# Layer-norm statistics moved partly to ScalarE and GpSimd in the output projection and down passes, and a staging choice for the first gate/up weights

A Trainium2 kernel in Tile, reviewed for correctness before it was run.

## The reference

~~~python
import math
import jax, jax.numpy as jnp
from jax import lax
import numpy as np
D_MODEL = 1024
BATCH = 1
SEQ = 1024
DEPTH = 2
DEC_BATCH = 1
DEC_SEQ = 64
PAST_LEN = 256
CHUNK = 64
Q_BLOCK = 128
N_MEM = 256
MEM_HEADS = 4
MEM_HD = 64
MEM_W = MEM_HEADS * MEM_HD
MIX_W = D_MODEL - MEM_W
RET_HEADS = 6
RET_HD = MIX_W // RET_HEADS
RET_THETA = 10000.0
DIFF_HEADS = 6
DIFF_HD = MIX_W // (2 * DIFF_HEADS)
ROPE_THETA = 500000.0
ROT_DIM = DIFF_HD // 4
D_FF = -(-8 * D_MODEL // (3 * 256)) * 256
ALPHA = (2 * DEPTH) ** 0.25
BETA = (8 * DEPTH) ** -0.25
N_RET = (DEPTH + 1) // 2
N_DIFF = DEPTH // 2
LN_EPS = 1e-5
NEG_INF = -1e30
kernel_name = "chunk_causal_retention_diffattn_memory_encoder_step"
def _lambda_init(layer_idx):
    return 0.8 - 0.6 * math.exp(-0.3 * layer_idx)
def _layer_norm(x, g, b):
    xf = x.astype(jnp.float32)
    mu = jnp.mean(xf, axis=-1, keepdims=True)
    var = jnp.mean(jnp.square(xf - mu), axis=-1, keepdims=True)
    return ((xf - mu) * lax.rsqrt(var + LN_EPS) * g.astype(jnp.float32) + b.astype(jnp.float32)).astype(x.dtype)
def _post_norm(x, y, g, b):
    return _layer_norm(ALPHA * x + y, g, b)
def _rope(x, pos, rot_dim, theta):
    half = rot_dim // 2
    inv_freq = jnp.exp(-math.log(theta) * jnp.arange(half, dtype=jnp.float32) * 2.0 / rot_dim)
    ang = pos.astype(jnp.float32)[:, None] * inv_freq[None, :]
    bshape = (pos.shape[0],) + (1,) * (x.ndim - 3) + (half,)
    cos = jnp.cos(ang).reshape(bshape)
    sin = jnp.sin(ang).reshape(bshape)
    xf = x.astype(jnp.float32)
    x1 = xf[..., :half]
    x2 = xf[..., half:rot_dim]
    out = jnp.concatenate([x1 * cos - x2 * sin, x1 * sin + x2 * cos, xf[..., rot_dim:]], axis=-1)
    return out.astype(x.dtype)
def _memory_attention(mq, mem_k, mem_v):
    B, S = mq.shape[:2]
    s = jnp.einsum('bshd,bmhd->bhsm', mq, mem_k).astype(jnp.float32) * MEM_HD ** -0.5
    p = jax.nn.softmax(s, axis=-1)
    o = jnp.einsum('bhsm,bmhd->bshd', p, mem_v.astype(jnp.float32))
    return o.reshape(B, S, MEM_W)
def _retention_scan(q, k, v, r0):
    B, S, H, DK = q.shape
    DV = v.shape[-1]
    cl = min(S, CHUNK)
    nc = S // cl
    log_g = jnp.log(1.0 - jnp.exp2(-5.0 - jnp.arange(H, dtype=jnp.float32)))
    idx = jnp.arange(cl, dtype=jnp.float32)
    decay_in = jnp.exp(jnp.abs(idx[:, None] - idx[None, :])[None] * log_g[:, None, None])
    xi = jnp.exp((idx + 1.0)[:, None] * log_g[None, :])
    zeta = jnp.exp((cl - 1.0 - idx)[:, None] * log_g[None, :])
    g_chunk = jnp.exp(cl * log_g)
    def to_chunks(t):
        return t.reshape(B, nc, cl, H, t.shape[-1]).transpose(1, 0, 2, 3, 4)
    def step(r, qkv):
        qc, kc, vc = qkv
        inner = jnp.einsum('bihd,bjhd->bhij', qc, kc) * decay_in
        o = (jnp.einsum('bhij,bjhe->bihe', inner, vc)
             + jnp.einsum('bihd,bhde->bihe', qc, r) * xi[None, :, :, None])
        r = g_chunk[None, :, None, None] * r + jnp.einsum('bjhd,bjhe,jh->bhde', kc, vc, zeta)
        return r, o
    r, o = lax.scan(step, r0, (to_chunks(q), to_chunks(k), to_chunks(v)))
    return o.transpose(1, 0, 2, 3, 4).reshape(B, S, H, DV), r
def _retention_mixer(x, pos, r0, mem_k, mem_v, w_in, gn_g):
    B, S, _ = x.shape
    proj = x @ w_in
    q, k, v, g, mq = jnp.split(proj, [MIX_W, 2 * MIX_W, 3 * MIX_W, 4 * MIX_W], axis=-1)
    q = _rope(q.reshape(B, S, RET_HEADS, RET_HD), pos, RET_HD, RET_THETA).astype(jnp.float32)
    k = _rope(k.reshape(B, S, RET_HEADS, RET_HD), pos, RET_HD, RET_THETA).astype(jnp.float32) * RET_HD ** -0.5
    v = v.reshape(B, S, RET_HEADS, RET_HD).astype(jnp.float32)
    o, r_new = _retention_scan(q, k, v, r0.astype(jnp.float32))
    mu = jnp.mean(o, axis=-1, keepdims=True)
    var = jnp.mean(jnp.square(o - mu), axis=-1, keepdims=True)
    o = ((o - mu) * lax.rsqrt(var + LN_EPS)).reshape(B, S, MIX_W) * gn_g.astype(jnp.float32)
    o = o * jax.nn.silu(g.astype(jnp.float32))
    m = _memory_attention(mq.reshape(B, S, MEM_HEADS, MEM_HD), mem_k, mem_v)
    return jnp.concatenate([o, m], axis=-1).astype(x.dtype), r_new
def _diff_project(x, pos, w_in):
    B, S, _ = x.shape
    proj = x @ w_in
    q, k, v, mq = jnp.split(proj, [MIX_W, 2 * MIX_W, 3 * MIX_W], axis=-1)
    q = _rope(q.reshape(B, S, DIFF_HEADS, 2, DIFF_HD), pos, ROT_DIM, ROPE_THETA)
    k = _rope(k.reshape(B, S, DIFF_HEADS, 2, DIFF_HD), pos, ROT_DIM, ROPE_THETA)
    v = v.reshape(B, S, DIFF_HEADS, 2 * DIFF_HD)
    mq = mq.reshape(B, S, MEM_HEADS, MEM_HD)
    return q, k, v, mq
def _diff_lambda(lq1, lk1, lq2, lk2, lam_init):
    f = jnp.float32
    return (jnp.exp(jnp.sum(lq1.astype(f) * lk1.astype(f)))
            - jnp.exp(jnp.sum(lq2.astype(f) * lk2.astype(f))) + lam_init)
def _diff_weighted_values(s, lam, vf):
    p = jax.nn.softmax(s, axis=-1)
    a = p[:, :, 0] - lam * p[:, :, 1]
    return jnp.einsum('bhqk,bkhe->bqhe', a, vf)
def _diff_attention_prompt(q, k, v, lam):
    B, S = q.shape[:2]
    nb = S // Q_BLOCK
    qb = q.reshape(B, nb, Q_BLOCK, DIFF_HEADS, 2, DIFF_HD).transpose(1, 0, 2, 3, 4, 5)
    key_chunk = jnp.arange(S) // CHUNK
    vf = v.astype(jnp.float32)
    def block(args):
        q_blk, b_idx = args
        s = jnp.einsum('bqhcd,bkhcd->bhcqk', q_blk, k).astype(jnp.float32) * DIFF_HD ** -0.5
        q_chunk = (b_idx * Q_BLOCK + jnp.arange(Q_BLOCK)) // CHUNK
        mask = key_chunk[None, :] <= q_chunk[:, None]
        s = jnp.where(mask, s, NEG_INF)
        return _diff_weighted_values(s, lam, vf)
    o = lax.map(block, (qb, jnp.arange(nb)))
    return o.transpose(1, 0, 2, 3, 4).reshape(B, S, DIFF_HEADS, 2 * DIFF_HD)
def _diff_attention_sample(q, k_all, v_all, lam):
    s = jnp.einsum('bqhcd,bkhcd->bhcqk', q, k_all).astype(jnp.float32) * DIFF_HD ** -0.5
    return _diff_weighted_values(s, lam, v_all.astype(jnp.float32))
def _diff_head_norm(o, subln_g, lam_init):
    B, S = o.shape[:2]
    ms = jnp.mean(jnp.square(o), axis=-1, keepdims=True)
    o = o * lax.rsqrt(ms + LN_EPS) * subln_g.astype(jnp.float32) * (1.0 - lam_init)
    return o.reshape(B, S, MIX_W)
def _swiglu(x, w_gate, w_up, w_down):
    return (jax.nn.silu(x @ w_gate) * (x @ w_up)) @ w_down
def setup_inputs(seed: int = 0) -> dict:
    key = jax.random.key(seed)
    ks = jax.random.split(key, 32)
    f = jnp.float32
    def nrm(k, shape, scale):
        return jax.random.normal(k, shape, f) * scale
    d_is = D_MODEL ** -0.5
    ret_cols = 4 * MIX_W + MEM_W
    ret_col_scale = jnp.ones((ret_cols,), f).at[2 * MIX_W:3 * MIX_W].set(BETA)
    diff_cols = 3 * MIX_W + MEM_W
    diff_col_scale = jnp.ones((diff_cols,), f).at[2 * MIX_W:3 * MIX_W].set(BETA)
    mem_col_scale = jnp.ones((2 * MEM_W,), f).at[MEM_W:].set(BETA)
    return {
        "x_prompt": nrm(ks[0], (BATCH, SEQ, D_MODEL), 1.0),
        "x_sample": nrm(ks[1], (DEC_BATCH, DEC_SEQ, D_MODEL), 1.0),
        "mem_prompt": nrm(ks[2], (BATCH, N_MEM, D_MODEL), 1.0),
        "cache_ret_state": nrm(ks[3], (N_RET, DEC_BATCH, RET_HEADS, RET_HD, RET_HD), 0.5),
        "cache_diff_k": nrm(ks[4], (N_DIFF, DEC_BATCH, PAST_LEN, DIFF_HEADS, 2 * DIFF_HD), 1.0),
        "cache_diff_v": nrm(ks[5], (N_DIFF, DEC_BATCH, PAST_LEN, DIFF_HEADS, 2 * DIFF_HD), BETA),
        "cache_mem_k": nrm(ks[6], (DEPTH, DEC_BATCH, N_MEM, MEM_HEADS, MEM_HD), 1.0),
        "cache_mem_v": nrm(ks[7], (DEPTH, DEC_BATCH, N_MEM, MEM_HEADS, MEM_HD), BETA),
        "ret_w_in": nrm(ks[8], (N_RET, D_MODEL, ret_cols), d_is) * ret_col_scale,
        "ret_gn_g": 1.0 + nrm(ks[9], (N_RET, MIX_W), 0.02),
        "diff_w_in": nrm(ks[10], (N_DIFF, D_MODEL, diff_cols), d_is) * diff_col_scale,
        "diff_lambda_q1": nrm(ks[11], (N_DIFF, DIFF_HD), 0.1),
        "diff_lambda_k1": nrm(ks[12], (N_DIFF, DIFF_HD), 0.1),
        "diff_lambda_q2": nrm(ks[13], (N_DIFF, DIFF_HD), 0.1),
        "diff_lambda_k2": nrm(ks[14], (N_DIFF, DIFF_HD), 0.1),
        "diff_subln_g": 1.0 + nrm(ks[15], (N_DIFF, 2 * DIFF_HD), 0.02),
        "w_mem_kv": nrm(ks[16], (DEPTH, D_MODEL, 2 * MEM_W), d_is) * mem_col_scale,
        "w_o": nrm(ks[17], (DEPTH, D_MODEL, D_MODEL), d_is * BETA),
        "ln1_g": 1.0 + nrm(ks[18], (DEPTH, D_MODEL), 0.02),
        "ln1_b": nrm(ks[19], (DEPTH, D_MODEL), 0.02),
        "w_gate": nrm(ks[20], (DEPTH, D_MODEL, D_FF), d_is),
        "w_up": nrm(ks[21], (DEPTH, D_MODEL, D_FF), d_is),
        "w_down": nrm(ks[22], (DEPTH, D_FF, D_MODEL), D_FF ** -0.5 * BETA),
        "ln2_g": 1.0 + nrm(ks[23], (DEPTH, D_MODEL), 0.02),
        "ln2_b": nrm(ks[24], (DEPTH, D_MODEL), 0.02),
    }
def reference(x_prompt, x_sample, mem_prompt, cache_ret_state, cache_diff_k, cache_diff_v,
              cache_mem_k, cache_mem_v, ret_w_in, ret_gn_g, diff_w_in, diff_lambda_q1,
              diff_lambda_k1, diff_lambda_q2, diff_lambda_k2, diff_subln_g, w_mem_kv, w_o,
              ln1_g, ln1_b, w_gate, w_up, w_down, ln2_g, ln2_b):
    Bp, Sp, _ = x_prompt.shape
    Bs, Ss, _ = x_sample.shape
    pos_p = jnp.arange(Sp)
    pos_s = PAST_LEN + jnp.arange(Ss)
    xp, xs = x_prompt, x_sample
    ret_p, ret_s, dkp, dvp, dks, dvs, mkp, mvp = [], [], [], [], [], [], [], []
    for i in range(DEPTH):
        j = i // 2
        mk_p, mv_p = jnp.split(mem_prompt @ w_mem_kv[i], 2, axis=-1)
        mk_p = mk_p.reshape(Bp, N_MEM, MEM_HEADS, MEM_HD)
        mv_p = mv_p.reshape(Bp, N_MEM, MEM_HEADS, MEM_HD)
        mkp.append(mk_p)
        mvp.append(mv_p)
        mk_s, mv_s = cache_mem_k[i], cache_mem_v[i]
        if i % 2 == 0:
            r0 = jnp.zeros((Bp, RET_HEADS, RET_HD, RET_HD), jnp.float32)
            hp, rp = _retention_mixer(xp, pos_p, r0, mk_p, mv_p, ret_w_in[j], ret_gn_g[j])
            hs, rs = _retention_mixer(xs, pos_s, cache_ret_state[j], mk_s, mv_s, ret_w_in[j], ret_gn_g[j])
            ret_p.append(rp.astype(xp.dtype))
            ret_s.append(rs.astype(xs.dtype))
        else:
            lam_init = _lambda_init(i)
            lam = _diff_lambda(diff_lambda_q1[j], diff_lambda_k1[j], diff_lambda_q2[j], diff_lambda_k2[j], lam_init)
            q, k, v, mq = _diff_project(xp, pos_p, diff_w_in[j])
            o = _diff_attention_prompt(q, k, v, lam)
            hp = jnp.concatenate([_diff_head_norm(o, diff_subln_g[j], lam_init),
                                  _memory_attention(mq, mk_p, mv_p)], axis=-1).astype(xp.dtype)
            dkp.append(k.reshape(Bp, Sp, DIFF_HEADS, 2 * DIFF_HD))
            dvp.append(v)
            q, k, v, mq = _diff_project(xs, pos_s, diff_w_in[j])
            k_all = jnp.concatenate(
                [cache_diff_k[j].reshape(Bs, PAST_LEN, DIFF_HEADS, 2, DIFF_HD).astype(k.dtype), k], axis=1)
            v_all = jnp.concatenate([cache_diff_v[j].astype(v.dtype), v], axis=1)
            o = _diff_attention_sample(q, k_all, v_all, lam)
            hs = jnp.concatenate([_diff_head_norm(o, diff_subln_g[j], lam_init),
                                  _memory_attention(mq, mk_s, mv_s)], axis=-1).astype(xs.dtype)
            dks.append(k.reshape(Bs, Ss, DIFF_HEADS, 2 * DIFF_HD))
            dvs.append(v)
        xp = _post_norm(xp, hp @ w_o[i], ln1_g[i], ln1_b[i])
        xp = _post_norm(xp, _swiglu(xp, w_gate[i], w_up[i], w_down[i]), ln2_g[i], ln2_b[i])
        xs = _post_norm(xs, hs @ w_o[i], ln1_g[i], ln1_b[i])
        xs = _post_norm(xs, _swiglu(xs, w_gate[i], w_up[i], w_down[i]), ln2_g[i], ln2_b[i])
    return (xp, xs, jnp.stack(ret_p), jnp.stack(ret_s), jnp.stack(dkp), jnp.stack(dvp),
            jnp.stack(dks), jnp.stack(dvs), jnp.stack(mkp), jnp.stack(mvp))
_drawn_inputs = setup_inputs
def setup_inputs(seed=0):
    import zlib
    import numpy as np
    out = dict(_drawn_inputs(seed))
    spreads = {}
    factors = {'cache_mem_k': 5.433,
     'cache_mem_v': 4.255,
     'ret_gn_g': 8.0,
     'diff_lambda_k1': 4.916,
     'diff_lambda_q2': 4.841,
     'diff_lambda_k2': 7.26,
     'diff_subln_g': 8.0}
    for name, (base, spread) in spreads.items():
        noise = np.random.default_rng([zlib.crc32(name.encode()), seed]).standard_normal(out[name].shape)
        drawn = base * np.exp(spread * noise) if base else spread * noise
        out[name] = __import__('jax').numpy.asarray(drawn.astype(out[name].dtype))
    for name, factor in factors.items():
        out[name] = (out[name] * factor).astype(out[name].dtype)
    return out
~~~

## The kernel before

This version passed the check below.

Parts that the change does not touch are left out, as marked.

~~~python
import math
from collections import deque
import numpy as np
import concourse.bacc as _bacc
import concourse.bass as bass
import concourse.tile as tile
from concourse import mybir
from concourse.bass_utils import run_bass_kernel_spmd
from concourse.masks import make_identity
F32 = mybir.dt.float32
F32R = mybir.dt.float32r
AF = mybir.ActivationFunctionType
OP = mybir.AluOpType
AX = mybir.AxisListType
D = 1024
SEQ = 1024
SAMP = 64
NTOK = SEQ + SAMP
KT = D // 128
NM = 256
MH = 4
HEADS = 6
HD = 128
DHD = 64
MIX = HEADS * HD
PAST = 256
CHUNK = 64
DFF = 2816
NFF = DFF // 128
DEPTH = 2
ALPHA = (2 * DEPTH) ** 0.25
EPS = 1e-5
LAM_INIT = 0.8 - 0.6 * math.exp(-0.3)
NEG = -1e30
SETS = ((0, 2, 1, 3, 8), (4, 6, 5, 7))
GROUPS = ((0, 288), (576, 256))
COLS = (32, 160, 320, 448, 576, 704, 832, 960, 0)
PAIRS = ((0, 2), (1, 3), (4, 6), (5, 7))
FIRSTS = tuple(a for a, _ in PAIRS)
SECONDS = tuple(b for _, b in PAIRS)
ORDER = (1, 7, 6, 5, 4, 3, 2)
NF = NFF // 2
TAKES = {7: ((1, 0, True), (1, 1, True)), 1: ((0, 0, True),), 6: ((1, 0, False),),
         5: ((0, 1, True), (1, 1, False)), 4: ((1, 0, False),), 3: ((0, 1, False),), 2: ((0, 0, False),)}
TAIL = 5
def col(t):
    return COLS[t]
RING_WORDS = 8192
RING_GATE_UP = 7168
SPARE = 6
EXTRA = 6
SPACING = 700
FIRST = 6
LOWLAG = 3000
LNLAG = 2
XTLAG = 1
# ... lines 57 to 62 left out
STEP = {
# ... lines 64 to 69 left out
RAWS = 2
# ... lines 71 to 101 left out
class Weights:
# ... lines 103 to 140 left out
    def add_into(self, load):
# ... lines 142 to 144 left out
        return j
    def add_unit(self, cols, raws, src, x=None, after_split=None, after_low=None):
        u = len(self.units)
        self.units.append((cols, raws, src, after_split, after_low))
# ... lines 149 to 169 left out
    def emit_raw(self):
# ... lines 171 to 179 left out
        elif tag == "raw":
            raw = k.rawp.tile([128, 2, 512], F32, name=f"raw{j}", tag="raw", bufs=RAWS)
# ... lines 182 to 188 left out
    def raw_ok(self):
# ... lines 190 to 199 left out
        return before is None or before in self.released or self.next_low > self.raws[before][3]
    def free(self, u, lag):
        kind, at, before = self.place[u]
        if kind == "extra" and not self.x_ready:
            return False
        if u in self.wait_xt and not self.k.xt_free:
            return False
        return all(v in self.done_at and self.k.pe - self.done_at[v] >= lag for v in before)
    def storage(self, u):
# ... lines 209 to 221 left out
        return self.x_tiles[at]
    def need(self, raws, u):
        while self.next_raw <= max(raws):
            while not self.raw_ok():
# ... lines 226 to 236 left out
    def emit_split(self):
# ... lines 238 to 249 left out
        if after_split:
            after_split()
        if u + 1 in self.before_split and (k.xt_free or u + 1 not in self.wait_xt):
            self.prepare(u + 1)
    def emit_low(self):
# ... lines 255 to 290 left out
class Kern:
# ... lines 292 to 308 left out
    def s2(self, shape, dt=F32, name="s2"):
        self.cnt = getattr(self, "cnt", 0) + 1
        return self.s2p.tile(shape, dt, name=f"{name}_{self.cnt}", tag="s2", bufs=NS2)
    def t4(self, shape, dt=F32, name="t4"):
        self.cnt = getattr(self, "cnt", 0) + 1
        return self.t4p.tile(shape, dt, name=f"{name}_{self.cnt}", tag="t4", bufs=NT4)
    def h9(self, shape, dt=F32, name="h9"):
        self.cnt = getattr(self, "cnt", 0) + 1
        return self.h9p.tile(shape, dt, name=f"{name}_{self.cnt}", tag="h9", bufs=2)
    def sm(self, shape, tag, bufs, dt=F32):
        self.cnt = getattr(self, "cnt", 0) + 1
        return self.smp.tile(shape, dt, name=f"{tag}_{self.cnt}", tag=tag, bufs=bufs)
    def ps(self, shape, tag="A"):
        self.cnt = getattr(self, "cnt", 0) + 1
        return self.psp.tile(shape, F32, name=f"ps{tag}_{self.cnt}", tag=tag, bufs=2)
    def split_h(self, h, src):
        self.nc.scalar.activation(h, src, AF.Copy)
    def split_l(self, l, src, h):
        self.nc.vector.tensor_tensor(l, src, h.bitcast(F32), op=OP.subtract)
    def new_end(self, dt):
        self.cnt = getattr(self, "cnt", 0) + 1
        self.ring_end = self.ringp.tile([128, RING_WORDS - RING_GATE_UP], dt, name=f"ring_{self.cnt}", tag="end", bufs=1)
    def new_xt(self):
        self.cnt = getattr(self, "cnt", 0) + 1
        self.xt = [self.xtp.tile([128, KT // 2, 2, NTOK], F32R, name=f"XT{e}_{self.cnt}", tag="xt", bufs=2) for e in range(2)]
    def rows(self, k, part, c, n):
        return self.xt[k // 4][:, k % 4, part, c:c + n]
    def plan_weights(self):
        W = self.W
# ... lines 338 to 350 left out
        def layer(l):
# ... lines 352 to 359 left out
            for h in range(HEADS):
                for k in range(0, KT, 2):
# ... lines 362 to 364 left out
                    for e in range(2):
                        src = win[(k + e) * 128:(k + e + 1) * 128, :blocks * MIX]
                        src = src.rearrange("p (b n) -> p b n", b=blocks)[:, :, h * 128:(h + 1) * 128]
                        loads.append((lambda raw, e=e: raw[:, e, :blocks * 128].rearrange("p (b n) -> p b n", b=blocks), src))
                    b = W.add(loads, blocks * 128, extra)
                    for e in range(2):
                        self.u_head[l, h, k + e] = (b + e, 0)
            W.ptr = 0
            wo = i["w_o"][l]
            for g in range(len(SETS)):
                for half in range(2):
                    for k in range(0, KT, 2):
                        b = W.add([(lambda raw: raw,
                                    wo[k * 128:(k + 2) * 128, half * 512:(half + 1) * 512].rearrange("(u p) n -> p u n", p=128))])
                        for e in range(2):
                            self.u_wo[l, g, half, k + e] = (b + e, 0)
            W.ptr, W.limit = 0, RING_GATE_UP
            self.plan_gate_up(l)
            W.ptr, W.limit = 0, RING_WORDS
            self.plan_down(l)
            W.ptr = 0
        kv(0)
        kv(1)
        layer(0)
        layer(1)
    def plan_gate_up(self, l):
        W = self.W
        raws, sums = {}, {}
        def raw(name, ff, tag):
            src = self.i[name][l][:, ff * 128:(ff + 1) * 128].rearrange("(k p) n -> p k n", p=128)
            return W.add_raw([(lambda raw: raw.rearrange("p u (k n) -> p (u k) n", k=4), src)], tag)
        def part(ff, which, half):
            return W.raw[raws[ff][which]][:, half, :]
        def combine(ff):
            tt = self.nc.gpsimd.tensor_tensor
            s1, s2 = (self.s2([128, 512], name="sum") for _ in range(2))
            sums[ff] = s1, s2
            tt(s1, part(ff, 1, 0), part(ff, 1, 1), op=OP.add)
            tt(s2, s1, part(ff, 0, 0), op=OP.subtract)
            tt(part(ff, 1, 0), part(ff, 0, 0), part(ff, 1, 0), op=OP.subtract)
        def combine4(ff):
            self.nc.gpsimd.tensor_tensor(sums[ff][1], part(ff, 0, 1), sums[ff][1], op=OP.subtract)
        def first(ff):
            raws[ff] = raw("w_gate", ff, "raw"), raw("w_up", ff, "t4")
            g, u = raws[ff]
            self.u_p[l, ff, 1] = W.add_unit(512, [g, u], lambda: part(ff, 0, 0), after_split=lambda: combine(ff))
        def last(ff):
            g, u = raws[ff]
            self.u_p[l, ff, 3] = W.add_unit(512, [g], lambda: sums[ff][1])
            self.u_p[l, ff, 4] = W.add_unit(512, [u], lambda: part(ff, 1, 1))
        for ff in range(NFF + 1):
            if ff == 1:
                last(0)
            if ff < NFF:
                first(ff)
            if ff > 1:
                last(ff - 1)
            if ff < NFF:
                g, u = raws[ff]
                self.u_p[l, ff, 2] = W.add_unit(512, [g], lambda ff=ff: part(ff, 0, 1))
                self.u_p[l, ff, 6] = W.add_unit(512, [u], lambda ff=ff: sums[ff][1], after_low=lambda ff=ff: combine4(ff))
                self.u_p[l, ff, 7] = W.add_unit(512, [u], lambda ff=ff: part(ff, 1, 0))
                self.u_p[l, ff, 5] = W.add_unit(512, [u], lambda ff=ff: sums[ff][0])
    def chain(self, f):
        return self.room[0][:, f, :]
    def b11(self, f):
        return self.room[1][:, f, :]
    def spare(self, j):
        at = NF + 2 * (j % 3)
        return self.room[j // 3][:, at:at + 2, :]
    def plan_down(self, l):
        W = self.W
        w = self.i["w_down"][l]
        tt = self.nc.gpsimd.tensor_tensor
        def block(f, odd, half):
            return w[(2 * f + odd) * 128:(2 * f + odd + 1) * 128, half * 512:(half + 1) * 512]
# ... lines 441 to 444 left out
        def pairs(odd, half):
# ... lines 446 to 448 left out
            return out
        def unit(p, f, raws, src, before=None, **kw):
            u = self.u_d[l, p, f] = W.add_unit(512, raws, src, **kw)
            if before:
                W.before_split[u] = before
# ... lines 454 to 499 left out
        for p, odd, half in ((3, 1, 1), (2, 1, 0)):
            todo = pairs(odd, half)
            for f in range(NF):
                if f % 2 == 0:
                    j = W.add_raw(todo[f])
                unit(p, f, [j], lambda j=j, f=f: W.raw[j][:, f % 2, :])
    def ncol(self, t):
        return 128 if t < 8 else 64
    def transposed(self, t, src, halves):
        n = self.ncol(t)
        if halves:
            pts = [self.ps([128, 4, 128], tag) for tag in ("pj", "A")]
# ... lines 512 to 524 left out
    def put_xt(self, t, pt, half=None):
        n = self.ncol(t)
        if t == 8:
            ks = slice(0, KT) if half is None else slice(4 * half, 4 * half + 4)
# ... lines 529 to 540 left out
    def own_tiles(self, g):
        if g == 0:
            big = {p: self.h9([128, 2, 4, 288], F32R, f"T{p}") for p in (6, 7)}
            low = [self.t4([128, 3, 288], F32R, "T4") for _ in range(2)]
            last = self.t4([128, 2, 288], F32R, "T4k")
            return big, low, last
        return {p: [self.t4([128, 4, 256], F32R, f"T{p}") for _ in range(2)] for p in (6, 7, 4)}
    def own(self, p, g, part, k, cs):
        t = self.T[g]
# ... lines 550 to 561 left out
    def pair(self, ta, tb, X):
# ... lines 563 to 572 left out
        cs = slice(at, at + n)
        y12, y22, t1, t2, t4 = (self.s2([128, 512], name="opd")[:, :4 * n].rearrange("p (k n) -> p k n", k=4)
                                for _ in range(5))
        nc.scalar.activation(y12, pb[:, 0:4], AF.Copy)
        nc.scalar.activation(y22, pb[:, 4:8], AF.Copy)
        nc.vector.tensor_tensor(t1, y12, pa[:, 0:4], op=OP.subtract)
        nc.vector.tensor_tensor(t2, y22, t1, op=OP.subtract)
        for e in range(2):
            h, l = (self.xt[e][:, :, j, ca:ca + n] for j in range(2))
            self.split_h(h, pa[:, 4 * e:4 * e + 4])
            self.split_l(l, pa[:, 4 * e:4 * e + 4], h)
        nc.vector.tensor_tensor(t4, pa[:, 4:8], t2, op=OP.subtract)
        nc.vector.tensor_tensor(y12, y22, y12, op=OP.subtract)
        if g not in self.T:
            self.T[g] = self.own_tiles(g)
        for src, xt in ((y22, 1), (t1, 0)):
            h, l = (self.xt[xt][:, :, e, cb:cb + n] for e in range(2))
            self.split_h(h, src)
            self.split_l(l, src, h)
        for src, p in ((t2, 6), (y12, 7), (t4, 4)):
            for ks in (slice(0, 4),) if p != 4 or g else (slice(0, 3), 3):
                h, l = (self.own(p, g, e, ks, cs) for e in range(2))
                self.split_h(h, src[:, ks])
                self.split_l(l, src[:, ks], h)
    def proj(self, t, n, unit, out, mark):
        c = col(t)
        def piece(k):
# ... lines 600 to 603 left out
                xh, xl = self.rows(k, 0, c, 128), self.rows(k, 1, c, 128)
                self.mm(out, xh, wh, k == 0, False, n)
                self.mm(out, xh, wl, False, False, n)
                self.mm(out, xl, wh, False, k == KT - 1, n)
            else:
                x = self.XS[:, k, :]
                self.mm(out, x, wh, k == 0, False, n)
                self.mm(out, x, wl, False, k == KT - 1, n)
            if mark and (k == KT - 1 or unit(k + 1)[0] != u):
                self.W.done(u)
        return [lambda k=k: piece(k) for k in range(KT)]
    def merge_sample(self, pj, n):
        tmp = self.s2([64, n], name="mrg")
        self.nc.scalar.activation(tmp, pj[0:64, :n], AF.Copy)
        self.nc.vector.tensor_tensor(tmp, pj[64:128, :n], tmp, op=OP.add)
        return tmp
    def rstd(self, var, n):
        r = self.sm([128, 1], "rstd", 4)
        self.nc.gpsimd.tensor_tensor(r[:n], var, self.mhalf[:n], op=OP.pow)
        return r
    def ln_stats(self, t, X):
        nc = self.nc
        n = self.ncol(t)
        st = self.sm([128, 2, 6], "st", 3)
        for e in range(2):
            nc.vector.bn_stats(st[:n, e], X[:n, e * 512:(e + 1) * 512])
        mv = self.sm([128, 4], "mv", 4)
        nc.vector.bn_aggr(mv[:n, 0:2], st[:n])
        nc.vector.tensor_scalar(mv[:n, 2:3], mv[:n, 1:2], EPS, None, op0=OP.add)
        return mv, self.rstd(mv[:n, 2:3], n)
    def ln_apply(self, t, X, g, b, stats, parts=1):
        nc = self.nc
        n = self.ncol(t)
        mv, r = stats
        w = D // parts
        for e in range(parts):
            cs = slice(e * w, (e + 1) * w)
            nc.vector.scalar_tensor_tensor(X[:n, cs], X[:n, cs], mv[:n, 0:1], g[:n, cs], op0=OP.subtract, op1=OP.mult)
            nc.vector.scalar_tensor_tensor(X[:n, cs], X[:n, cs], r[:n], b[:n, cs], op0=OP.mult, op1=OP.add)
    def ln_next(self, q, t, X, g, b, after, parts=1, last=None, lag=1):
        q.append((t, self.ln_stats(t, X[t])))
        while len(q) > (0 if t == last else lag):
            u, st = q.popleft()
            self.ln_apply(u, X[u], g, b, st, parts)
            after(u)
    def load_row(self, src):
        t = self.t4([128, D], name="gb")
        self.nc.sync.dma_start(t, bcast_rows(src, D))
        return t
    def stack_keys(self, ks, pt):
        self.split_h(ks, pt)
        self.nc.vector.tensor_tensor(ks[64:128], pt[64:128], ks[64:128].bitcast(F32), op=OP.subtract)
    def dup(self, out, src, n, g):
        self.nc.scalar.activation(
            out[:n].rearrange("p (g d e) -> p g d e", g=g, d=2),
            src[:n].rearrange("p (g e) -> p g e", g=g)[:, :, None, :].to_broadcast([n, g, 2, 64]), AF.Copy)
    def mem_keys(self, ks, kt, dup):
        pt = self.ps([128, MH, 128])
        for hd in range(MH):
            self.tr(pt[:, hd, :], dup[:, hd * 128:(hd + 1) * 128], self.ident)
        self.stack_keys(ks[:, :, kt * 128:(kt + 1) * 128], pt)
    def mem_cache(self, l):
        nc = self.nc
        ks = self.t4([128, MH, NM], F32R, "KSs")
        v = self.s2([128, 2, 256], name="Vs")
        nc.sync.dma_start(v, self.i["cache_mem_v"][l, 0].rearrange("(a p) h e -> p a (h e)", p=128))
        dups = []
        for kt in range(2):
            d = self.s2([128, 512], name="kdup")
            src = self.i["cache_mem_k"][l, 0, kt * 128:(kt + 1) * 128]
            for e in range(2):
                nc.sync.dma_start(d.rearrange("p (g d e) -> p g d e", g=MH, d=2)[:, :, e, :], src)
            dups.append(d)
        def fin():
            for kt in range(2):
                self.mem_keys(ks, kt, dups[kt])
        return ks, v, fin
    def mem_item(self, l, t, keys, HT):
        nc = self.nc
        n = self.ncol(t)
        s = {}
        def start():
# ... lines 686 to 706 left out
        def S1():
            sp = s["sp"]
            mx = self.sm([128, MH, 3], "mx", 3)
            nc.vector.reduce_max(mx[:n, :, 0], sp[:n], axis=AX.X)
            nc.vector.tensor_scalar(mx[:n, :, 0], mx[:n, :, 0], -0.125, None, op0=OP.mult)
            e = s["e"] = self.h9([128, MH, NM], name="me")
            for hd in range(MH):
                nc.scalar.activation(e[:n, hd], sp[:n, hd], AF.Exp, bias=mx[:n, hd, 0:1], scale=0.125,
                                     accum_out=mx[:n, hd, 1:2])
            s["mx"] = mx
        def S2():
            e, mx = s["e"], s["mx"]
            nc.vector.reciprocal(mx[:n, :, 2], mx[:n, :, 1])
            for hd in range(MH):
                nc.vector.tensor_scalar(e[:n, hd], e[:n, hd], mx[:n, hd, 2:3], None, op0=OP.mult)
        def X():
            pt = self.ps([128, 2, MH, 128], "S")
# ... lines 724 to 729 left out
        def V():
# ... lines 731 to 737 left out
            for e in range(2):
                nc.scalar.activation(HT[t][e * 64:(e + 1) * 64, 6:8, :n], ov[e * 64:(e + 1) * 64, :, e, :n], AF.Copy)
        return {"start": start, "E": E, "T": T, "S": S, "S1": S1, "S2": S2, "X": X, "V": V}
    def ret_head(self, h):
        nc = self.nc
        hd = self.sm([128, 256], "hd", 2)
        nc.sync.dma_start(hd[:, 0:128], self.i["c_dm"][h])
        nc.sync.dma_start(hd[:, 128:256], bcast_rows(self.i["c_xi"][h], 128))
        return {"dm": hd[:, 0:128], "xi": hd[:, 128:256], "g": 1.0 - 2.0 ** (-5.0 - h)}
    def ret_item(self, h, t, hs, HT):
        nc = self.nc
        n = self.ncol(t)
        s = {}
        def start():
            if t == 0:
                hs.update(self.ret_head(h))
            s["rt"] = self.sm([128, 192], "rt", 1)
            nc.sync.dma_start(s["rt"][:n], self.i["c_rrope"][t * 128:t * 128 + n, :])
            if t == 8:
# ... lines 757 to 848 left out
    def diff_item(self, h, t, hs, HT):
# ... lines 850 to 956 left out
        def V():
# ... lines 958 to 964 left out
            nc.vector.tensor_copy(on[:n], op[:n])
            st = self.sm([128, 6], "gst", 2)
            nc.vector.bn_stats(st[:n], on[:n])
            nc.vector.bn_aggr(mx[:n, 13:15], st[:n])
            nc.vector.scalar_tensor_tensor(mx[:n, 15:16], mx[:n, 13:14], mx[:n, 13:14], mx[:n, 14:15],
                                           op0=OP.mult, op1=OP.add)
            nc.vector.tensor_tensor(mx[:n, 15:16], mx[:n, 15:16], mx[:n, 12:13], op=OP.add)
            s["rstd"] = self.rstd(mx[:n, 15:16], n)
        def V2():
            nc.scalar.activation(s["on"][:n], s["on"][:n], AF.Copy, scale=s["rstd"][:n])
        def O():
            pt = self.ps([128, 128])
            self.tr(pt[:, :n], s["on"][:n], self.ident[:n, :n])
            nc.scalar.activation(HT[t][:, h, :n], pt[:, :n], AF.Copy, scale=self.scol)
        return {"start": start, "E": E, "T": T, "S": S, "S1": S1, "S2": S2, "X": X, "V": V, "V2": V2, "O": O}
    def mixer(self, l, keys, hooks):
        HT = {}
        items = []
        for t in range(9) if l == 0 else SECONDS + FIRSTS + (8,):
            items.append(("m", t, self.mem_item(l, t, keys, HT)))
        for h in range(HEADS):
            hs = {}
            for t in range(9):
                mk = self.ret_item if l == 0 else self.diff_item
                items.append((h, t, mk(h, t, hs, HT) if l == 0 else self.diff_item(h, t, hs, HT)))
        X = {}
        N = len(items)
        for t in SETS[0]:
            items.append(("w", t, self.wo_item(l, 0, t, 0, X)))
        M = len(items)
        def get(i, st):
            if 0 <= i < M:
                f = items[i][2].get(st)
                if f:
                    f()
                if st == "O" and items[i][0] == HEADS - 1:
                    self.split_ht(items[i][1], HT)
        for i in range(M):
# ... lines 1003 to 1008 left out
            if kind == "m":
                if t < 8:
                    HT[t] = self.t4([128, KT, 128], name=f"HT{t}")
                else:
                    HT[t] = self.ht8p.tile([128, KT, 64], F32, name=f"HT8_{l}", tag="ht8", bufs=1)
# ... lines 1014 to 1018 left out
            fill(1 if t == 0 else 0)
            late = l == 1 and i > 9 and items[i - 1][1] == 8 and items[i - 1][0] != "w"
            for lag, op in STEP["m" if kind == "m" else "s" if late else "w" if kind == "w" else l]:
                if op == "f":
                    fill(lag)
                else:
                    get(i - lag, op)
                    if op == "O":
                        while self.pending:
# ... lines 1028 to 1030 left out
    def split_ht(self, t, HT):
        if t == 8:
            self.XS = self.t4([128, KT, 128], F32R, "XS")
        self.put_xt(t, HT[t])
    def x_src(self, l, t):
        n = self.ncol(t)
        if l:
            return self.spill[l, t]
        return self.i["x_prompt"][0, t * 128:(t + 1) * 128, :] if t < 8 else self.i["x_sample"][0]
    def wo_item(self, l, g, t, half, X):
        nc = self.nc
        n = self.ncol(t)
        cs = slice(half * 512, (half + 1) * 512)
        s = {}
        def start():
            if half == 0:
                X[t] = self.t4([128, D], name=f"X{t}")
                nc.sync.dma_start(X[t][:n], self.x_src(l, t))
            s["pj"] = self.ps([128, 512], "pj")
            return self.proj(t, 512, lambda k: self.u_wo[l, g, half, k], s["pj"], t == SETS[g][-1])
        def E():
            pj = s["pj"]
            nc.vector.scalar_tensor_tensor(X[t][:n, cs], X[t][:n, cs], ALPHA, pj[:n], op0=OP.mult, op1=OP.add)
            if t == 8:
                nc.vector.tensor_tensor(X[t][:n, cs], pj[64:128], X[t][:n, cs], op=OP.add)
        return {"start": start, "E": E}
    def wo(self, l, X):
        nc = self.nc
        q = deque()
        g, b = self.load_row(self.i["ln1_g"][l]), self.load_row(self.i["ln1_b"][l])
        self.T = {}
        todo = deque()
        passes = [(0, 1), (1, 0), (1, 1)]
        def after(u):
            nc.gpsimd.dma_start(self.mid[l, u], X[u][:self.ncol(u)])
            if u == 8 or u in (2, 3, 6, 7):
                todo.append((step, lambda: self.pair(8 if u == 8 else u - 2, u, X)))
        step = 0
        for st, half in passes:
            for t in SETS[st]:
                it = self.wo_item(l, st, t, half, X)
                for f in it["start"]():
                    f()
                it["E"]()
                if half:
                    self.ln_next(q, t, X, g, b, after, last=SETS[1][-1])
                elif q:
                    u, stt = q.popleft()
                    self.ln_apply(u, X[u], g, b, stt)
                    after(u)
                if todo and todo[0][0] < step:
                    todo.popleft()[1]()
                step += 1
        self.t4_raws = True
        self.pending.extend(f for _, f in todo)
    def gate_up(self, l):
        nc = self.nc
        W = self.W
        tags = ["pj", "A"]
        st = {"i": 0}
        w = [n for _, n in GROUPS]
        off = [0, w[0]]
        s = {}
        def bank():
            st["i"] += 1
            return self.ps([128, 512], tags[st["i"] % 2])
        def product(ff, p, g, start, last):
            n = w[g]
            u = self.u_p[l, ff, p]
            sl = W.get(u)
            out = s[ff, {1: "c1", 6: "c1", 5: "c1", 3: "c1", 2: "c2", 7: "c3", 4: "c3"}[p], g][:, :n]
            for k in range(4):
                wh, wl = sl[:, 0, k * 128:(k + 1) * 128], sl[:, 1, k * 128:(k + 1) * 128]
                xh, xl = self.moving(p, g, 0, k), self.moving(p, g, 1, k)
                self.mm(out, wh, xh, start and k == 0, False, n, chain=True)
                self.mm(out, wh, xl, False, False, n, chain=True)
                self.mm(out, wl, xh, False, k == 3, n, chain=True)
# ... lines 1108 to 1113 left out
        def P1(ff, g, last=True):
            s[ff, "c1", g] = bank()
            product(ff, 1, g, True, last)
            nc.scalar.activation(tile(ff, "s1", g), s[ff, "c1", g][:, :w[g]], AF.Copy)
        def P2(ff, g, last=True):
            s[ff, "c2", g] = bank()
# ... lines 1120 to 1123 left out
        def P6(ff, g, last=True):
            product(ff, 6, g, False, last)
            nc.scalar.activation(tile(ff, "s2", g), s[ff, "c1", g][:, :w[g]], AF.Copy)
        def P7(ff, g, last=True):
            if ff == 0:
# ... lines 1129 to 1134 left out
        def P5(ff, g, last=True):
            product(ff, 5, g, False, last)
            a = tile(ff, "s4", g)
            nc.scalar.activation(a, s[ff, "c1", g][:, :w[g]], AF.Copy)
            nc.vector.tensor_tensor(a, s[ff, "c3", g][:, :w[g]], a, op=OP.add)
        def P3(ff, g, last=True):
            product(ff, 3, g, False, last)
            a, b = tile(ff, "s4", g), tile(ff, "g2", g)
            nc.scalar.activation(b, s[ff, "c1", g][:, :w[g]], AF.Silu)
            nc.vector.tensor_tensor(a, a, b, op=OP.mult)
        def P4(ff, g, last=True):
            product(ff, 4, g, False, last)
            a, b = tile(ff, "s1", g), tile(ff, "s2", g)
            nc.vector.tensor_tensor(b, s[ff, "c3", g][:, :w[g]], b, op=OP.add)
            nc.vector.tensor_tensor(a, a, b, op=OP.mult)
            if last:
                operands(ff)
        later = deque()
        def store(dst, src):
            later.append([6, dst, src])
        def flush(all=False):
            for x in later:
                x[0] -= 1
            while later and (all or later[0][0] <= 0):
                _, dst, src = later.popleft()
                (nc.gpsimd if dst.dtype == F32R else nc.sync).dma_start(dst, src)
        def stage(i):
            return self.ring_end[:, 512 * i:512 * (i + 1)]
        def operands(ff):
            f, odd = ff // 2, ff % 2
            a, b = s[ff, "s1"], s[ff, "s4"]
            hs = self.sm([128, 128], "hn", 3, F32R)
            for e, x in enumerate((a, b)):
                self.split_h(hs[:, 32 * e:32 * e + 32], x[:, 0:32])
                self.split_l(hs[:, 64 + 32 * e:96 + 32 * e], x[:, 0:32], hs[:, 32 * e:32 * e + 32])
            a, b = a[:, 32:544], b[:, 32:544]
            store(self.hs[l, odd, f // 4][:, f % 4, :], hs)
            tt = nc.gpsimd.tensor_tensor
            if not odd:
                store(self.ho[l, 1, f], a)
# ... lines 1175 to 1195 left out
        for ff in range(1, NFF + 1):
# ... lines 1197 to 1201 left out
            for P, f in both:
                if f == 0 and ff == 1:
                    P(0, 1)
                elif f < NFF:
# ... lines 1206 to 1219 left out
    def load_sample(self, l, odd, part):
        x = self.hsam[odd, part] = self.s2([128, 4, 128], F32R, "hs")
        n = min(4, NF - 4 * part)
        self.nc.gpsimd.dma_start(x[:, :n], self.hs[l, odd, part][:, :n])
    def split_op(self, i):
        raw = self.hraw.pop(i)
        if i < 2:
            x = self.t4([128, 2, 512], F32R, "hT")
            if i == 0:
                self.keep = x
# ... lines 1230 to 1235 left out
    def down(self, l):
        nc = self.nc
        W = self.W
# ... lines 1239 to 1241 left out
        self.room = [self.xtp.tile([128, NF + SPARE, 512], F32, name=f"room{e}_{self.cnt}", tag="xt", bufs=2) for e in range(2)]
        self.xt_free = True
        self.hslots = [self.h9([128, 2, 2, 512], F32R, "hT") for _ in range(2)]
        X = {}
        lq = deque()
        todo = deque()
        ln = {}
        def load_x(t):
            X[t] = self.t4([128, D], name=f"X{t}")
            nc.gpsimd.dma_start(X[t][:self.ncol(t)], self.mid[l, t])
        def load_rows():
            ln["g"], ln["b"] = self.load_row(self.i["ln2_g"][l]), self.load_row(self.i["ln2_b"][l])
        def take(t, half, ps, first):
            x = X[t][:, half * 512:(half + 1) * 512]
            if first:
                nc.vector.scalar_tensor_tensor(x, x, ALPHA, ps, op0=OP.mult, op1=OP.add)
            else:
                nc.vector.tensor_tensor(x, ps, x, op=OP.add)
        def take_sample(half, ps, first):
            x = X[8][:64, half * 512:(half + 1) * 512]
            if first:
                nc.vector.scalar_tensor_tensor(x, x, ALPHA, ps[0:64], op0=OP.mult, op1=OP.add)
            else:
                nc.vector.tensor_tensor(x, ps[0:64], x, op=OP.add)
            nc.vector.tensor_tensor(x, ps[64:128], x, op=OP.add)
        def after(u):
            n = self.ncol(u)
            if l == DEPTH - 1:
                q = nc.gpsimd if u in SECONDS else nc.sync
                q.dma_start(self.o[0][0, u * 128:(u + 1) * 128, :] if u < 8 else self.o[1][0], X[u][:n])
            else:
                nc.gpsimd.dma_start(self.spill[l + 1, u], X[u][:n])
                self.pending.append(lambda: self.to_xt(u, X[u], True))
        def norm(t, last=None):
            self.ln_next(lq, t, X, ln["g"], ln["b"], after, 2 if l == DEPTH - 1 and last else 1, last)
        def product(p, f, pair, out, start, stop):
            s = W.get(self.u_d[l, p, f])
            wh, wl = s[:, 0], s[:, 1]
            h = self.hop[ORDER.index(p) * NF + f]
            c = slice(128 * pair, 128 * pair + 128)
            self.mm(out, h[:, 0, c], wh, start, False, 512, chain=True)
            self.mm(out, h[:, 0, c], wl, False, False, 512, chain=True)
            self.mm(out, h[:, 1, c], wh, False, stop, 512, chain=True)
        def sample(f, odd, unit, out):
            s = W.get(unit)
            x = self.hsam[odd, f // 4][:, f % 4, :]
            self.mm(out, x, s[:, 0], f == 0, False, 512)
            self.mm(out, x, s[:, 1], False, f == NF - 1, 512)
        done = {"load": 2, "split": 0}
        def ahead(i, loads, splits):
            while done["split"] < min(7 * NF, i + splits):
                k = done["split"]
                if done["load"] <= k:
                    self.load_h(l, done["load"])
                    done["load"] += 1
                self.split_op(k)
                done["split"] += 1
            while done["load"] < min(7 * NF, i + loads):
                self.load_h(l, done["load"])
                done["load"] += 1
        chores = {}
        def chore(p, f, fn):
            chores.setdefault((p, f), []).append(fn)
        for j, t in enumerate(FIRSTS + (8,) + SECONDS):
            chore(1, 1 + j, lambda t=t: load_x(t))
        chore(1, 2, lambda: self.load_sample(l, 0, 1))
        chore(1, 6, lambda: self.load_sample(l, 0, 2))
        chore(4, 2, load_rows)
        for j in range(3):
            chore(4, 1 + 3 * j, lambda j=j: self.load_sample(l, 1, j))
        for j, t in enumerate(SECONDS):
            chore(3, 1 + 2 * j, lambda t=t: norm(t))
        def banks(kind):
# ... lines 1315 to 1318 left out
        V = None
        ahead(0, 3, 2)
        for k, p in enumerate(ORDER):
            if p == 1:
                V = banks("V")
# ... lines 1324 to 1332 left out
            for f in range(whole):
# ... lines 1334 to 1336 left out
                for pair in range(4):
                    product(p, f, pair, dps[pair], f == 0 and p not in (6, 5), f == NF - 1 and p not in (1, 6))
                    if f == NF - 1:
                        end(pair)
                    if pair == 1:
                        ahead(i, 6, 3)
                    elif pair == 3 and self.pending and p in (3, 2):
                        self.pending.popleft()()
                if sam:
# ... lines 1346 to 1366 left out
    def run(self):
# ... lines 1368 to 1370 left out
        self.ident = const.tile([128, 128], F32, name="ident")
        mem = []
        for a in range(2):
            m = self.t4([128, D], name="mem")
            nc.sync.dma_start(m, i["mem_prompt"][0, a * 128:(a + 1) * 128, :])
            mem.append(m)
        self.plan_weights()
        make_identity(nc, self.ident)
# ... lines 1379 to 1381 left out
        def load_x(t):
            xs[t] = self.t4([128, D], name=f"x{t}")
            nc.sync.dma_start(xs[t][:self.ncol(t)], self.x_src(0, t))
        self.ring = self.ringp.tile([128, RING_GATE_UP], F32R, name="ring")
        self.new_end(F32R)
        self.new_xt()
        self.mhalf = const.tile([128, 1], F32, name="mhalf")
        nc.vector.memset(self.mhalf, -0.5)
        self.gcol = const.tile([128, HEADS], F32, name="gcol")
        self.scol = const.tile([128, 1], F32, name="scol")
        self.zeta = const.tile([128, 2 * HEADS], F32, name="zeta")
        self.nlam = const.tile([128, 1], F32, name="nlam")
        lv = self.s2([128, 4, 64], name="lv")
        self.spill = {(1, t): self.drp.tile([self.ncol(t), D], F32, name=f"spill{t}") for t in range(9)}
        self.mid = {(l, t): self.drp.tile([self.ncol(t), D], F32, name=f"mid{l}_{t}") for l in range(DEPTH) for t in range(9)}
        self.ho = {(l, p, f): self.drp.tile([128, 512], F32, name=f"ho{l}_{p}_{f}")
                   for l in range(DEPTH) for p in ORDER for f in range(NF)}
        self.hs = {(l, odd, j): self.drp.tile([128, 4, 128], F32R, name=f"hs{l}_{odd}_{j}")
# ... lines 1400 to 1410 left out
        sp_k = self.drp.tile([128, MH, NM], F32R, name="sp_k")
        sp_v = self.drp.tile([128, 2, 256], F32, name="sp_v")
# ... lines 1413 to 1453 left out
        ld = const.tile([128, 2], F32, name="ld")
# ... lines 1455 to 1460 left out
        for l in range(DEPTH):
# ... lines 1462 to 1480 left out
            X = self.mixer(l, keys, hooks)
# ... lines 1482 to 1485 left out
def build(shapes, out_shapes):
    nc = _bacc.Bacc("TRN2", target_bir_lowering=False, num_devices=1)
    ins = {k: nc.dram_tensor(f"in_{k}_dram", s, F32, kind="ExternalInput").ap() for k, s in shapes.items()}
    outs = [nc.dram_tensor(f"out_{j}_dram", s, F32, kind="ExternalOutput").ap() for j, s in enumerate(out_shapes)]
    with tile.TileContext(nc) as tc:
        kern = Kern(tc, ins, outs)
        with tc.tile_pool(name="const", bufs=1) as kern.constp, \
                tc.tile_pool(name="xt", bufs=1) as kern.xtp, \
                tc.tile_pool(name="ring", bufs=1) as kern.ringp, \
                tc.tile_pool(name="raw", bufs=RAWS) as kern.rawp, \
                tc.tile_pool(name="t4", bufs=NT4) as kern.t4p, \
                tc.tile_pool(name="h9", bufs=2) as kern.h9p, \
                tc.tile_pool(name="ht8", bufs=1) as kern.ht8p, \
                tc.tile_pool(name="s2", bufs=NS2) as kern.s2p, \
                tc.tile_pool(name="sm", bufs=2) as kern.smp, \
                tc.tile_pool(name="ps", bufs=2, space=bass.MemoryType.PSUM) as kern.psp, \
                tc.tile_pool(name="dr", bufs=1, space=bass.MemoryType.DRAM) as kern.drp:
# ... lines 1503 to 1515 left out
~~~

## The change

The change takes load off VectorE by computing the layer-norm mean and variance of selected token tiles with two ScalarE activations that accumulate along the row, with the small scalings done on GpSimd. The new `ln_stats_act` returns the same mean and reciprocal deviation as `ln_stats`, so `ln_apply` stays as it was. It is used in `wo` for the first set and two tiles of the second, and in `down` for the tiles that finish early. The first `w_up` block is also staged in the `raw` buffers, so that its load need not wait for `t4` space.

~~~diff
--- before.py
+++ after.py
@@ -404,9 +404,9 @@
             tt(part(ff, 1, 0), part(ff, 0, 0), part(ff, 1, 0), op=OP.subtract)
         def combine4(ff):
             self.nc.gpsimd.tensor_tensor(sums[ff][1], part(ff, 0, 1), sums[ff][1], op=OP.subtract)
         def first(ff):
-            raws[ff] = raw("w_gate", ff, "raw"), raw("w_up", ff, "t4")
+            raws[ff] = raw("w_gate", ff, "raw"), raw("w_up", ff, "t4" if ff else "raw")
             g, u = raws[ff]
             self.u_p[l, ff, 1] = W.add_unit(512, [g, u], lambda: part(ff, 0, 0), after_split=lambda: combine(ff))
         def last(ff):
             g, u = raws[ff]
@@ -630,8 +630,19 @@
         mv = self.sm([128, 4], "mv", 4)
         nc.vector.bn_aggr(mv[:n, 0:2], st[:n])
         nc.vector.tensor_scalar(mv[:n, 2:3], mv[:n, 1:2], EPS, None, op0=OP.add)
         return mv, self.rstd(mv[:n, 2:3], n)
+    def ln_stats_act(self, t, X):
+        nc = self.nc
+        n = self.ncol(t)
+        mv = self.sm([128, 4], "mv", 4)
+        junk = self.h9([128, D], name="sq")
+        nc.scalar.activation(junk[:n], X[:n], AF.Copy, accum_out=mv[:n, 0:1])
+        nc.gpsimd.tensor_scalar(mv[:n, 1:2], mv[:n, 0:1], -1.0 / D, 0.0, op0=OP.mult, op1=OP.add)
+        nc.gpsimd.tensor_scalar(mv[:n, 0:1], mv[:n, 0:1], 1.0 / D, 0.0, op0=OP.mult, op1=OP.add)
+        nc.scalar.activation(junk[:n], X[:n], AF.Square, bias=mv[:n, 1:2], accum_out=mv[:n, 3:4])
+        nc.gpsimd.tensor_scalar(mv[:n, 2:3], mv[:n, 3:4], 1.0 / D, EPS, op0=OP.mult, op1=OP.add)
+        return mv, self.rstd(mv[:n, 2:3], n)
     def ln_apply(self, t, X, g, b, stats, parts=1):
         nc = self.nc
         n = self.ncol(t)
         mv, r = stats
@@ -639,10 +650,10 @@
         for e in range(parts):
             cs = slice(e * w, (e + 1) * w)
             nc.vector.scalar_tensor_tensor(X[:n, cs], X[:n, cs], mv[:n, 0:1], g[:n, cs], op0=OP.subtract, op1=OP.mult)
             nc.vector.scalar_tensor_tensor(X[:n, cs], X[:n, cs], r[:n], b[:n, cs], op0=OP.mult, op1=OP.add)
-    def ln_next(self, q, t, X, g, b, after, parts=1, last=None, lag=1):
-        q.append((t, self.ln_stats(t, X[t])))
+    def ln_next(self, q, t, X, g, b, after, parts=1, last=None, lag=1, act=False):
+        q.append((t, self.ln_stats_act(t, X[t]) if act else self.ln_stats(t, X[t])))
         while len(q) > (0 if t == last else lag):
             u, st = q.popleft()
             self.ln_apply(u, X[u], g, b, st, parts)
             after(u)
@@ -1072,9 +1083,9 @@
                 for f in it["start"]():
                     f()
                 it["E"]()
                 if half:
-                    self.ln_next(q, t, X, g, b, after, last=SETS[1][-1])
+                    self.ln_next(q, t, X, g, b, after, last=SETS[1][-1], act=t in SETS[0] + SETS[1][:2])
                 elif q:
                     u, stt = q.popleft()
                     self.ln_apply(u, X[u], g, b, stt)
                     after(u)
@@ -1272,9 +1283,9 @@
             else:
                 nc.gpsimd.dma_start(self.spill[l + 1, u], X[u][:n])
                 self.pending.append(lambda: self.to_xt(u, X[u], True))
         def norm(t, last=None):
-            self.ln_next(lq, t, X, ln["g"], ln["b"], after, 2 if l == DEPTH - 1 and last else 1, last)
+            self.ln_next(lq, t, X, ln["g"], ln["b"], after, 2 if l == DEPTH - 1 and last else 1, last, act=t in SECONDS)
         def product(p, f, pair, out, start, stop):
             s = W.get(self.u_d[l, p, f])
             wh, wl = s[:, 0], s[:, 1]
             h = self.hop[ORDER.index(p) * NF + f]
~~~

## The check

The check is the build for the chip, then a run in the instruction-level simulator with its race detector on. The run must end, and the outputs must be finite and agree with the reference within bounds. The ways it can end:

A. it passes
B. a data race: two accesses to the same memory (SBUF, PSUM or DRAM) that nothing orders, a PSUM bank conflict among them
C. a semaphore race: a wait that different increments can meet, or an increment or clear that is not ordered with a wait and can change what the wait sees
D. deadlock or hang: instructions wait on each other for ever, whether the build finds the cycle, the simulator stops, or the run times out
E. NaN or inf turns up in an output or on the way
F. wrong values: finite, but they differ from the reference by more than the check allows
G. a read of memory that was never written or still holds another tile's data, or an access out of bounds
H. the build refuses the kernel: no space, an operand or instruction that the hardware rules do not allow, or a check of the builder such as low-precision accumulation
I. the chip stops the program with an error

## The review, before the run

**Slots of the `h9` tag.** This is the main risk. `ln_stats_act` takes `junk = self.h9([128, D], name="sq")`, and `h9` has `bufs=2`. The other users of that tag near the new calls are long-lived:
- `own_tiles(0)` takes both slots for `T6` and `T7`, which `gate_up` reads through `moving` for every `ff`.
- `self.hslots` in `down` takes both slots for the split operands.

**Trace of `wo`, pass (0, 1).** The tiles come in the order 0, 2, 1, 3, 8, the lag is 1, and all five use `act=True`.
- Step 0: junk for tile 0; nothing is popped.
- Step 1: junk for tile 2; tile 0 is applied.
- Step 2: junk for tile 1; tile 2 is applied, and `after(2)` queues `(2, pair(0, 2))`. The test `todo[0][0] < step` is 2 < 2, so it does not run yet.
- Step 3: junk for tile 3; tile 1 is applied. Now 2 < 3, so `pair(0, 2)` runs. Group 0 is not yet in `self.T`, so `own_tiles(0)` makes `T6` and `T7`, and the splits write them.
- Step 4: tile 8 asks for a seventh `h9` tile.

The first-write order on the tag is junk 0, 2, 1, 3, `T6`, `T7`, junk 8. The first four junk tiles release quickly, and `T6` and `T7` then hold both slots. Junk 8 must wait until every access to one of them is done.

Those accesses include `pair(8, 8, X)`, which writes sample columns of the same tiles: `COLS[8]` is 0 and group 0 is `(0, 288)`. They also include the later products 6 and 7 of `gate_up`, which read all 288 columns. `pair(8, 8, X)` needs `X[8]` after `ln_apply`. That needs `rstd`, which needs `mv[:n, 3:4]`, the accumulator of the activation that writes junk 8.

The cycle is closed: junk 8 → statistics of tile 8 → `pair(8, 8, X)` → last access to `T6`/`T7` → slot for junk 8. Reordering other ready work cannot break it, since the tag's first writes keep code order. Junk for tiles 4 and 6 would queue behind it. The old `bn_stats` path used only `sm` tiles, so it had no such edge.

**`down`.** `chore(3, 1 + 2 * j, ...)` calls `norm` with `act=True` while both `hslots` are live. Splits continue to the end of `ORDER`, so junk would wait for the end of product 2. In layer 0 the normalised tiles feed `to_xt`, popped inside products 3 and 2, which may form a second cycle through PSUM tags. The omitted lines leave this open, but the first cycle does not depend on it.

**First `w_up` in `raw`.** Block 0 now uses both `RAWS = 2` slots. Units 2, 6, 7 and 5 of block 0 precede `last(0)`, and `last(0)` precedes `first(1)`. All consumers of block 0 are therefore planned before the next `raw` load, and no conflict shows in the visible lines.

**Numerics.** The sum is scaled to −mean for the `Square` bias and to +mean for `ln_apply`. The centred square sum becomes variance plus EPS through `1.0 / D, EPS`. This is the reference's two-pass form in fp32. `accum_out` without prior clearing matches the existing use in `mem_item`.

**Operands.** `X`, `junk` and `mv` are all in SBUF, so GpSimd touches no PSUM, which the Trainium skill's "PSUM — Partial Sum Buffer" forbids. `junk` is 4096 bytes per partition, below the 9216 of `T6`, so the tag does not grow.

**Races and small buffers.** `mv[:n, 0:1]` is read for the negated mean before it is overwritten, and Tile orders these accesses. `mv` has 4 buffers, enough for a lag of one. Only `[:n]` is read, so the 64-row tile has no unwritten rows.

The place that deserves the least trust is the `h9` junk tile for tile 8, after `own_tiles(0)`.

A 3%, B 1%, C 0.5%, D 91%, E 0.5%, F 1%, G 1%, H 1.5%, I 0.5%.

Forecast: D.

## The result

The version deadlocked.

~~~text
DeadlockException: Deadlock detected!
Tile room1_1397_11384 (needed by I-11401, InstDMACopy from kernel.py::444) is waiting for a slot of tag 'xt' of pool 'xt' (bufs=2); all of that tag's slots are held by XT0_8_110, XT1_8_111.
Tile rt_1675_14120 (needed by I-14121, InstDMACopy from kernel.py::869) is waiting for a slot of tag 'rt' of pool 'sm' (bufs=1); all of that tag's slots are held by rt_1660_14015.
Tile sq_1047_5756 (needed by I-5757, InstActivation from kernel.py::639) is waiting for a slot of tag 'h9' of pool 'h9' (bufs=2); all of that tag's slots are held by T6_1040_5715, T7_1041_5716.
Tile raw52_6258 (needed by I-6259, InstDMACopy from kernel.py::185) is waiting for a slot of tag 'raw' of pool 'raw' (bufs=2); all of that tag's slots are held by raw50_6015, raw51_6027.
If the tiles on a line above must be live at the same time, raise bufs= for their tag or give some of them another tag.
  line 1523, in kernel: nc = build({k: v.shape for k, v in arrays.items()}, out_shapes)
  line 1501, in build: with tile.TileContext(nc) as tc:
~~~

## The repair

A later version passed the same check. Against the failing version:

~~~diff
--- before.py
+++ after.py
@@ -629,19 +629,19 @@
             nc.vector.bn_stats(st[:n, e], X[:n, e * 512:(e + 1) * 512])
         mv = self.sm([128, 4], "mv", 4)
         nc.vector.bn_aggr(mv[:n, 0:2], st[:n])
         nc.vector.tensor_scalar(mv[:n, 2:3], mv[:n, 1:2], EPS, None, op0=OP.add)
         return mv, self.rstd(mv[:n, 2:3], n)
     def ln_stats_act(self, t, X):
         nc = self.nc
         n = self.ncol(t)
         mv = self.sm([128, 4], "mv", 4)
-        junk = self.h9([128, D], name="sq")
+        junk = self.s2([128, D], mybir.dt.bfloat16, "sq")
         nc.scalar.activation(junk[:n], X[:n], AF.Copy, accum_out=mv[:n, 0:1])
         nc.gpsimd.tensor_scalar(mv[:n, 1:2], mv[:n, 0:1], -1.0 / D, 0.0, op0=OP.mult, op1=OP.add)
         nc.gpsimd.tensor_scalar(mv[:n, 0:1], mv[:n, 0:1], 1.0 / D, 0.0, op0=OP.mult, op1=OP.add)
         nc.scalar.activation(junk[:n], X[:n], AF.Square, bias=mv[:n, 1:2], accum_out=mv[:n, 3:4])
         nc.gpsimd.tensor_scalar(mv[:n, 2:3], mv[:n, 3:4], 1.0 / D, EPS, op0=OP.mult, op1=OP.add)
         return mv, self.rstd(mv[:n, 2:3], n)
     def ln_apply(self, t, X, g, b, stats, parts=1):
         nc = self.nc
         n = self.ncol(t)
~~~

## Why

**The fault.** `ln_stats_act` takes its scratch output from a tag with two slots: `junk = self.h9([128, D], name="sq")`. In `wo`, that same tag holds the group-0 operands of products 6 and 7 into the following gate/up phase: `big = {p: self.h9([128, 2, 4, 288], F32R, f"T{p}") for p in (6, 7)}`.

**Order in code.** Pass (0, 1) takes tiles 0, 2, 1, 3, 8 with a lag of one.
- Steps 0 to 3 write junk for tiles 0, 2, 1, 3. Those tiles are dead once their `Square` has run.
- At step 2 tile 2 is applied and `after(2)` queues `pair(0, 2)`. It runs at the end of step 3, when `todo[0][0] < step` reads 2 < 3.
- This is the first pair, so `self.T[g] = self.own_tiles(g)` creates T6 and T7 and the splits write them. Both `h9` slots are now taken.
- Step 4 is tile 8, with `act=True`. Its junk comes after T6 and T7 in code order.

The printed names agree. `own_tiles(0)` takes five counter values: T6 1040, T7 1041, two T4 tiles and T4k (1042 to 1044). Step 4 then takes its `pj` bank (1045), `mv` (1046) and junk (1047). The message names `sq_1047_5756`, with the slots held by `T6_1040_5715, T7_1041_5716`. The waiting line, 639, is the `AF.Copy` activation.

**The cycle.** T6 and T7 are released only after all their accesses, and some of those come later in code order.
- `pair(8, 8, X)` runs after tile 8 is applied and writes sample columns of T6 and T7. Group 0 follows from `COLS[8]` = 0 and `GROUPS[0]` = (0, 288); the lines that set `g` in `pair` are left out.
- `gate_up` then reads T6 and T7 in products 6 and 7, through `moving`, whose lines are left out.

`pair(8, 8, X)` needs `X[8]` after `ln_apply`. That needs `rstd`, then `mv[:n, 3:4]`, then the `Square` activation, then the junk tile. The junk tile needs the release of T6 or T7. Reordering ready work cannot break this.

**The other tool lines.** The last number in each name is later than that of `sq`, and the repair, which touches none of their tags, shows that none is the start.
- `room1_1397` waits for the first `XT` pair, which layer 0's pairs still have to write and its gate/up still has to read.
- `rt_1675` is requested in the lines of `diff_item`, in layer 1.
- `raw52` waits for `raw50` and `raw51`, whose readers lie partly in lines left out, so its chain is not traced here.

**The repair.** The only changed line is `junk = self.s2([128, D], mybir.dt.bfloat16, "sq")`. Junk leaves `h9`, so tile 8's statistics no longer wait for T6 or T7. That removes the edge that closed the cycle and is a cure, not a silencing. Because the allocation sits in the helper, it covers `down` as well.

The bf16 dtype makes the tile 2048 bytes per partition, the same as the `[128, 512]` fp32 tiles of `s2`, so that tag does not grow. It costs no accuracy in the sums: junk is never read, and the Trainium skill's page on ScalarE activation tables says the accumulator adds the fp32 results.

The repair leaves the `act=` arguments, the GpSimd scalings and `"t4" if ff else "raw"` as they were, and that version passed. None of them is a fault by itself, and the `raw52` line is not evidence against the staging change.

**Not settled.** In `down`, `self.hslots` takes both `h9` slots, and the same helper ran there for `SECONDS`. Whether that would have been a second deadlock is not shown. A third `h9` slot would take another 9216 bytes per partition, and whether that fits is not shown (not run).

## On a chip

No program for a chip came out of this version, since the build stopped over the slots. If the same waits were issued by hand the engines would wait on each other for ever; this rests on the cycle in the code and on the Trainium skill's page on debugging hangs, which lists an unsatisfiable set of waits as a cause.

## The review in hindsight

The review was right in letter, place and mechanism. The deciding step was listing the tag's first writes in code order: "The first-write order on the tag is junk 0, 2, 1, 3, `T6`, `T7`, junk 8." It came from running the lag and the `todo` test step by step, which put `own_tiles(0)` at the end of step 3 and tile 8's junk directly after it. The tool names exactly that waiter and those two holders.

It then went past "the slot is busy" and closed the loop through `mv[:n, 3:4]`, `rstd`, `ln_apply` and `pair(8, 8, X)`. That separates a deadlock from a mere delay.

It also cleared the first `w_up` staging and the numerics, and both stayed unchanged in the version that passed. Its suspicion about `down` was marked as open, and the run does not decide it.

## What to carry to other kernels

When a helper gets a scratch tile from an existing tag, list every tile of that tag in the order of first writes, and mark which ones stay live across a phase. If long-lived tiles fill all slots before a later call of the helper, ask whether the last access of every one of them depends, directly or through other steps, on that call's result; if so, the build deadlocks however short-lived the scratch is. Count the deferred and lagged calls step by step, since here four calls came before the long-lived tiles and the fifth came after. In a report with several waiting tiles, start from the one earliest in code order and test whether the others lie downstream.
